# A change to a kernel

A Trainium2 kernel in raw Bass. Each change is traced through the code before it is run; then its result is given, and at the end why.

## The inputs

From the reference program:

~~~python
D_MODEL = 1024
BATCH = 1
SEQ = 128
DEPTH = 2
DEC_BATCH = 1
DEC_SEQ = 256
PAST_LEN = 128
GRID_W = 64
D_CONV = 512
CONV_K = 31
N_HEADS = 8
QK_NOPE = 64
QK_ROPE = 32
QK_DIM = QK_NOPE + QK_ROPE
V_DIM = 64
Q_LORA = 256
KV_LORA = 128
N_GROUPS = 4
EXPERTS_PER_GROUP = 4
N_EXPERTS = N_GROUPS * EXPERTS_PER_GROUP
TOP_K_IN_GROUP = 2
D_EXPERT = 256
ROPE_BASE = 10000.0
Q_BLOCK = 128
EPS = 1e-6
IN_W = 2 * D_CONV + Q_LORA + KV_LORA + QK_ROPE + 2 * D_MODEL
kernel_name = 'hybrid_conv_mla_hmoe_diffusion_step'
~~~

The reference program's inputs, by name, type and shape:

~~~text
x_prompt: float32 [1, 128, 1024]
x_sample: float32 [1, 256, 1024]
cache_ckv: float32 [1, 2, 128, 128]
cache_krope: float32 [1, 2, 128, 32]
c: float32 [1, 1024]
c_ctx: float32 [1024]
w_ada: float32 [2, 1024, 6144]
b_ada: float32 [2, 6144]
norm1: float32 [2, 1024]
w_in: float32 [2, 1024, 3488]
q_lora_norm: float32 [2, 256]
w_uq: float32 [2, 256, 768]
kv_lora_norm: float32 [2, 128]
w_ukv: float32 [2, 128, 1024]
q_norm: float32 [2, 96]
k_norm: float32 [2, 96]
w_o: float32 [2, 512, 1024]
conv_dw: float32 [2, 31, 512]
conv_dw_b: float32 [2, 512]
conv_ln_g: float32 [2, 512]
conv_ln_b: float32 [2, 512]
w_pw2: float32 [2, 512, 1024]
w_out: float32 [2, 1024, 1024]
norm2: float32 [2, 1024]
w_group: float32 [2, 1024, 4]
b_group: float32 [2, 4]
w_expert: float32 [2, 1024, 16]
b_expert: float32 [2, 16]
w1: float32 [2, 16, 1024, 256]
w3: float32 [2, 16, 1024, 256]
w2: float32 [2, 16, 256, 1024]
~~~

## The kernel

This version passes the check below. Parts that the changes do not touch are left out, as marked.

~~~python
from contextlib import ExitStack
import numpy as np
import concourse.bass as bass
from concourse import mybir
F32 = mybir.dt.float32
I32 = mybir.dt.int32
F32R = mybir.dt.float32r
ALU = mybir.AluOpType
ACT = mybir.ActivationFunctionType
AX_X = mybir.AxisListType.X
P = 128
LAYERS = 2
# ... lines 13 to 51 left out
def pre_stream(l):
    ada = iter([("ada", n) for n in range(ADA_FIRST, ADA_UNITS)])
    if l == 0:
        out = []
        for b in range(FIRST_STEPS):
            out += [("first", b), ("first", FIRST_STEPS + b)]
# ... lines 58 to 63 left out
    else:
        out = [next(ada) for _ in range(ADA_AHEAD)] + [("lat", 0), ("lat", 1), next(ada)]
        for c in range(KC):
            out += [("glu", c), next(ada)]
        out += [("uq", 0), ("ukv", 0)]
    for c in range(KD):
        out += [("gate", c)] + [next(ada) for _ in range(GATE_ADAS[l][c])]
    nxt = iter(range(ADA_FIRST))
    for name in ("wo", "pw2"):
        for c in range(2):
            out += [(name, c), ("next", next(nxt))]
    for c in range(4):
        out.append(("wout", c))
        out += [("next", next(nxt)) for _ in range(NEXT_WOUT[c])]
    assert not list(nxt)
    return out
PRE = [[e for e in pre_stream(l) if l < LAYERS - 1 or e[0] != "next"] for l in range(LAYERS)]
PRE_AT = [{e: n for n, e in enumerate(units)} for units in PRE]
PRE_UNITS = [len(units) for units in PRE]
PRE_BASE = [sum(PRE_UNITS[:l]) for l in range(LAYERS + 1)]
PAIR = 2
PAIRS = GROUPS // PAIR
PAIR_EXPERTS = PAIR * EPG
PAIR_UNITS = 3 * PAIR_EXPERTS
SPLIT = [e for e in PRE[0] if e[0] in ("lat", "glu", "gate", "wo", "pw2", "wout")]
SPLIT_AT = {e: n for n, e in enumerate(SPLIT)}
PRE_SPLITS = len(SPLIT)
EARLY_SPLITS = SPLIT_AT[("wo", 0)]
MOE_PLACES = 4
def place_of(n):
    if SPLIT_AT[("gate", 0)] <= n < EARLY_SPLITS:
        return (n - SPLIT_AT[("gate", 0)]) % 2
    return (n - EARLY_SPLITS + 2) % 3 if n >= EARLY_SPLITS else n % 3
def pair_stream():
    out = [("up", 0, 0), ("up", 0, 1)]
    for e in range(PAIR_EXPERTS - 1):
        out += [("up", e + 1, 0), ("up", e + 1, 1), ("down", e, 0)]
    return out + [("down", PAIR_EXPERTS - 1, 0)]
STREAM = pair_stream()
STREAM_AT = {e: n for n, e in enumerate(STREAM)}
_FIELDS = [("b_ada", 48), ("norm1", KD), ("norm2", KD), ("dw", KC * TAPS), ("dw_b", KC), ("ln_g", KC),
           ("ln_b", KC), ("q_lora", QL // P), ("kv_lora", 1), ("q_norm", QK), ("k_norm", QK),
           ("route_b", GROUPS + EXPERTS), ("route_w", KD * (GROUPS + EXPERTS)),
           ("cache_ckv", PAST), ("cache_kr", ROPE)]
FIELD = {}
NPAR = 0
for _n, _w in _FIELDS:
    FIELD[_n] = (NPAR, NPAR + _w)
    NPAR += _w
NR = GROUPS + EXPERTS
C_ID, C_ONE, C_TRI, C_SLOT, C_FOLD, C_ROPE, C_ORD, C_ADA = 0, 128, 256, 384, 512, 544, 544 + 64, 544 + 68
NCONST = C_ADA + 16
CONV_DIAG = 2 * KD - 3
CONV_PARTS = KD
QUAD = 32
QUADS = P // QUAD
CONV_GLU = [0, 8, 8, 10]
CONV_GATES = [12, 6, 6, 6, 6, 6, 6, 9]
BACK_BANKS = (2, 3, 6, 7, 0, 1, 4, 5)
BACK_EARLY = 3
QUARTERS = 4
def pair_steps(last):
    out = [("split", 3), ("split", 4), ("gate", 0), ("split", 5), ("turn", 0), ("split", 6)]
    for e in range(1, PAIR_EXPERTS - 1):
        out += [("gate", e), ("split", 3 * e + 4)]
        if e == EPG:
            out += [("sum", 0), ("sum", 1)]
        out += [("split", 3 * e + 5), ("turn", e)]
        if e == 2:
            out.append(("places", 0))
        out.append(("split", 3 * e + 6))
    out += [("gate", PAIR_EXPERTS - 1), ("split", PAIR_UNITS + 1), ("turn", PAIR_EXPERTS - 1)]
    out += [("gather", 0), ("gather", 1), ("split", PAIR_UNITS + 2), ("sum", 2), ("sum", 3), ("gather", 2),
            ("gather", 3), ("weights", 0)]
    return [(kind, n) for kind, n in out
            if not last or kind not in ("gather", "weights") and not (kind == "split" and n >= PAIR_UNITS)]
def adas_after(l, kind, c):
    n = PRE_AT[l][(kind, c)] + 1
    out = []
    while n < PRE_UNITS[l] and PRE[l][n][0] in ("ada", "next"):
        out.append(PRE[l][n])
        n += 1
# ... lines 146 to 151 stand in the diff
WEIGH_LAG = 6
STEPS = SCORES + WEIGH_LAG
PROBS = 7
TURNED = 4
SCORE_BANKS = (0, 1, 2)
TURN_BANKS = (3, 4, ADA_BANK)
WO_AHEAD = {SCORES: 0, SCORES + 2: 1, SCORES + 4: 2, STEPS - 1: 3}
def score_of(i):
    p, t, a = i // (2 * TT), i % (2 * TT) // 2, i % 2
    return 2 * p + a, t
def attention_steps():
    out = []
    for i in range(STEPS):
        if i < SCORES:
            out.append(("scores", i))
        if 0 <= i - TURN_LAG < SCORES:
            out.append(("turn", i - TURN_LAG))
        n = i - WEIGH_LAG
        if n >= 0 and n % 2:
            out.append(("weigh", n // 2))
        if i in WO_AHEAD:
            out.append(("wo", WO_AHEAD[i]))
    return out
def pre_jobs():
    jobs = []
    def add(name, index, taker, bank=None):
        if bank is None:
            bank = add.next
            add.next = (add.next + 1) % add.banks
        jobs.append((name, index, bank, taker))
    add.next, add.banks = 0, ADA_BANK
    add("ss", 0, "act")
    for t in range(TT):
        add("lat", t, "dve", 4 + t)
    for c in range(KC):
        add("glu_a", c, "dve")
        add("glu_b", c, "act")
        if c == LATT_AFTER:
            for n in range(3):
                add("latT", n, "dve")
    for j in range(QUADS):
        add("cpart", j, "act")
    for j in range(2 * TT):
        add("q", j, "act")
    for t in range(KT):
        add("k", t, "act")
        add("v", t, "act")
    add("csum", 0, "act")
    for c in range(KD):
        add("gate", 2 * c, "act")
        add("gate", 2 * c + 1, "act")
    add("mean", 0, "dve")
    for h in range(H):
        add("qT", h, "act")
    add("var", 0, "act")
    for h in range(H):
        add("kT", h, "act")
    for kind, n in attention_steps():
        if kind == "scores":
            add("s", n, "act", SCORE_BANKS[n % 3])
        elif kind == "turn":
            add("pT", n, "act" if n % 2 else "dve", TURN_BANKS[n % 3])
        elif kind == "weigh" and n % TT == TT - 1:
            add("oT", n // TT, "dve", 5 + n // TT % 2)
    add.next, add.banks = 0, ADA_BANK
    for c in range(KD):
        add("wo", c, "dve")
    add("srow", 0, "act")
    for c in range(KD):
        add("pw2", c, "dve")
    for c in range(KD):
        add("wout", c, "dve", c % 2)
        if 1 <= c <= HROW_EARLY:
            add("hrow", c - 1, "dve", 5 + (c - 1) % 2)
    add("lrow", 0, "act", 2)
    add("ss", 1, "act", 3)
    add("lg", 0, "dve", 4)
    for c in range(HROW_EARLY, KD):
        add("hrow", c, "dve", 5 + c % 2 if c < KD - 1 else 0)
    add("rank", 0, "dve", 3)
    return jobs
JOBS = pre_jobs()
JOB = {(n, i): k for k, (n, i, _, _) in enumerate(JOBS)}
FULL_JOBS = [j for j in JOBS if j[0] != "o"]
FULL = {(n, i): k for k, (n, i, _, _) in enumerate(FULL_JOBS)}
TAKEN = {}
for _who in ("act", "dve"):
    for _k, (_n, _i, _, _) in enumerate([j for j in JOBS if j[3] == _who]):
# ... lines 240 to 244 left out
def build(nc, wpre, wmoe, x0, cond, par_in, const_in, x_out, ckv_out, kr_out):
    ctx = ExitStack()
    with ctx:
        def sem(name):
            return ctx.enter_context(nc.semaphore(name))
# ... lines 250 to 268 left out
        const = place("const", NCONST)
# ... lines 270 to 289 left out
        rounds, before = counts[0:1, 0:LAYERS], counts[0:1, LAYERS:2 * LAYERS + 1]
# ... lines 291 to 409 left out
        ps = ctx.enter_context(nc.psum_tensor("ps", [P, 8, 512], F32))
        ident = const[:, C_ID:C_ID + P]
        ones = const[:, C_ONE:C_ONE + P]
        tri = const[:, C_TRI:C_TRI + P]
        slot_no = const[:, C_SLOT:C_SLOT + P]
        fold = const[:, C_FOLD:C_FOLD + QUAD]
        rope = const[:, C_ROPE:C_ROPE + 64].rearrange("p (t s a f) -> p t s a f", t=2, s=2, a=2)
        order4 = const[:, C_ORD:C_ORD + 4]
# ... lines 418 to 429 left out
        raw_used = sem("raw_used")
# ... lines 431 to 501 left out
        x_moe = sem("x_moe")
# ... lines 503 to 536 left out
        def ps_of(name, index=0):
            return ps[:, JOBS[JOB[(name, index)]][2], :]
# ... lines 539 to 557 left out
        def _(sp):
            sp.dma_start(cond_sb[:, :, :], cond).then_inc(loaded, 16)
            sp.dma_start(const[:, :], const_in).then_inc(loaded, 16)
# ... lines 561 to 575 left out
                    elif l > 0:
                        sp.wait_ge(split_lo, base + (n - SLOTS + 2))
                    sp.dma_start(slot(pre_slot(l, n)), wpre[PRE_BASE[l] + n]).then_inc(w_landed[pre_slot(l, n)], 16)
                def experts(i, pair, layers_first=False):
                    split_base = splits_before(sp, l, i)
                    for m in range(PAIR_UNITS):
                        at = moe_slot(l, m)
                        if layers_first and m < SLOTS:
                            wait_read(PRE_UNITS[l] - SLOTS + m)
                        else:
                            sp.wait_ge(split_lo, split_base + (PRE_SPLITS + m - SLOTS + 2))
                        sp.dma_start(slot(at), wmoe[l, pair, m]).then_inc(w_landed[at], 16)
                experts(done, 0, layers_first=True)
                for pair in range(1, PAIRS):
                    experts(done + pair, pair)
                sp.wait_ge(routed, l + 1)
                n = passes(sp, l)
                with sp.If(n > 1):
                    with sp.Fori(1, n) as p:
                        with sp.Fori(0, PAIRS) as pair:
                            experts(done + p * PAIRS + pair, pair)
                with sp.Else():
                    pass
            total = rounds_before(sp, LAYERS)
            for c in range(0, KD, 2):
                sp.wait_ge(x_moe, total * KD + (c + 2))
                sp.dma_start(x_out[:, c:c + 2, :], x[:, c:c + 2, :]).then_inc(x_stored, 16)
            sp.wait_ge(x_stored, 16 * KD // 2)
            sp.wait_ge(ckv_stored, 32 * LAYERS)
        @block.gpsimd
        def _(pool):
            pool.dma_start(par, par_in[0]).then_inc(par_loaded, 16)
            for l in range(LAYERS):
                pool.wait_ge(squares_added, l + 1)
                settle(pool)
                nc.gpsimd.memset(u[:, :, :], 0.0).then_inc(u_cleared, 1)
                pool.wait_ge(par_loaded, l * 16 + 16)
                pool.wait_ge(loaded, 32)
                nc.gpsimd.tensor_tensor(conv_diag, fold.unsqueeze(1).broadcast_to([P, TAPS, QUAD]),
                                        dw[:, 0, :].unsqueeze(2).broadcast_to([P, TAPS, QUAD]), ALU.mult
                                        ).then_inc(taps_spread, 1)
                wait_taken(pool, l, "latT", 2)
                pool.dma_start(ckv_out[l], ckvT[:, 0:CTX]).then_inc(ckv_stored, 16)
                pool.dma_start(kr_out[l], kr[:, 0, :]).then_inc(ckv_stored, 16)
                for i in range(SCORES):
                    n = CTX if score_of(i)[1] == 0 else LAT + PAST
                    pool.wait_ge(sums_inverted, l * SCORES + (i + 1))
                    nc.gpsimd.tensor_scalar(probs[i % PROBS][:, 0:n], probs[i % PROBS][:, 0:n], row_sum[:, i:i + 1], None,
                                            ALU.mult).then_inc(probs_scaled, 1)
                if l < LAYERS - 1:
                    pool.wait_ge(routed, l + 1)
                    pool.dma_start(par, par_in[l + 1]).then_inc(par_loaded, 16)
        @block.tensor
        def _(pe):
            mm = nc.tensor.matmul
            held = []
            def first(ins):
                if held:
                    ins.then_inc(held.pop(0), 1)
                return ins
            def transposes(out, srcs):
                for n, src in enumerate(srcs):
                    m = nc.tensor.transpose(out[:, n * P:(n + 1) * P], src, ident)
                    if n == 0 and len(srcs) > 1:
                        first(m)
                return m
            def product(out, lhs, rhs):
                n = len(lhs)
                for i in range(n):
                    m = mm(out, lhs[i], rhs[i], start=(i == 0), stop=(i == n - 1))
                    if i == 0 and n > 1:
                        first(m)
                return m
            def split_product(out, lhs, rhs, start=True, stop=True, await_chunk=None):
                n = len(lhs)
                for i, ((lh, ll), (rh, rl)) in enumerate(zip(lhs, rhs)):
                    if await_chunk is not None:
                        await_chunk(i)
                    for j, (a, b) in enumerate(((lh, rh), (lh, rl), (ll, rh))):
                        m = mm(out, a, b, start=(start and i == 0 and j == 0), stop=(stop and i == n - 1 and j == 2))
# ... lines 656 to 661 stand in the diff
                for c in range(2):
                    for j in range(4):
                        m = mm(ps[32 * j:32 * j + 32, ADA_BANK, 0:ADA_COLS], condp[:, 2 * j + c, at:at + 32], w[:, 2 * j + c, :],
                               start=(u == 0 and c == 0), stop=(u == units - 1 and c == 1))
                        if c == 0 and j == 0:
                            first(m)
                return m
            def ada_columns(batches):
                pe.wait_ge(ada_taken, batches)
                for c in range(2):
                    m = mm(ps[:, ADA_BANK, c * 32:(c + 1) * 32], ada_rows[:, c * P:(c + 1) * P], fold, start=True, stop=True)
                    if c == 0:
                        first(m)
                m.then_inc(adaT_full, 1)
            pe.wait_ge(loaded, 32)
            pe.wait_ge(condp_ready, 1)
            for l in range(LAYERS):
                done = rounds_before(pe, l)
                base = splits_before(pe, l, done)
                base16 = landed16(pe, done)
                def begin(name, index=0, source=None):
                    j = JOB[(name, index)]
                    bank = JOBS[j][2]
                    earlier = [(n, i) for n, i, b, _ in JOBS[:j] if b == bank][-1:] + ([source] if source else [])
                    last = {TAKEN[e][0]: e for e in sorted(earlier, key=lambda e: TAKEN[e][1])}
                    for e in last.values():
                        wait_taken(pe, l, *e)
                    return ps[:, bank, :]
                def raw_unit(kind, c):
                    at = PRE_AT[l][(kind, c)]
                    pe.wait_ge(w_landed[pre_slot(l, at)], base16 + turns_in(l, at))
                    return slot(pre_slot(l, at))
                def split_unit(kind, c, chunks, width=None):
                    n = SPLIT_AT[(kind, c)]
                    wait_made(pe, base, n)
                    used = chunks * width if width else UNIT
                    hi, lo = (v3(a[place_of(n)][:, 0:used], chunks) for a in (w_hi, w_lo))
                    return lambda a, b: [(hi[:, d, a:b], lo[:, d, a:b]) for d in range(chunks)]
                def pairs(hi, lo, chunks, a, b):
                    return [(hi[:, d, a:b], lo[:, d, a:b]) for d in range(chunks)]
                def first_rows(b, k):
                    if k == 0:
                        pe.wait_ge(adaT_taken, b)
                    m = ada_rows_of(raw_unit("first", k * FIRST_STEPS + b), k, 2)
                    if k == 1:
                        m.then_inc(ada_full, 1)
                    held.append(raw_used)
                def ada(entry):
                    kind, n = entry
                    first_unit, end = ADA_PARTS[kind]
                    w = raw_unit(kind, n)
                    if n == first_unit:
                        pe.wait_ge(adaT_taken, batches_before(l, kind))
                        if kind == "next":
                            wait_taken(pe, l, "pT", max(i for i in range(SCORES) if TURN_BANKS[i % 3] == ADA_BANK))
                        else:
                            pe.wait_ge(x_moe, done * KD + (BACK_BANKS.index(ADA_BANK) + 1))
                    m = ada_rows_of(w, n - first_unit, end - first_unit)
                    if n == end - 1:
                        m.then_inc(ada_full, 1)
                    held.append(raw_used)
                def square_sum():
                    out = begin("ss", 0)
                    pe.wait_ge(squares_added, l + 1)
                    mm(out[:, 0:TOK], ones, rs[:, 0:TOK], start=True, stop=True).then_inc(psum_full, 1)
                def latent(c, outs):
                    w = split_unit("lat", c // 4, 4, LAT_W)(0, LAT_W)
                    pe.wait_ge(h_ready, l * KD + (c + 1))
                    for t in range(TT):
                        m = split_product(outs[t][:, 0:LAT_W], pairs(h_hi, h_lo, KD, t * P, (t + 1) * P)[c:c + 1],
                                          w[c % 4:c % 4 + 1], start=(c == 0), stop=(c == KD - 1))
                        if c == KD - 1:
                            m.then_inc(psum_full, 1)
                    if c % 4 == 3:
                        held.append(split_used)
                if l == 0:
                    first_rows(0, 0)
                    square_sum()
                    first_rows(0, 1)
                    ada_columns(1)
                    outs = [begin("lat", t) for t in range(TT)]
                    for b in range(1, FIRST_STEPS):
                        first_rows(b, 0)
                        first_rows(b, 1)
                        ada_columns(b + 1)
                        latent(2 * b - 2, outs)
                        latent(2 * b - 1, outs)
                    latent(KD - 2, outs)
                    latent(KD - 1, outs)
# ... lines 751 to 758 stand in the diff
                        if c == LAT_ADA:
                            for e in adas_after(l, "lat", 1):
                                ada(e)
                tokens = pairs(h_hi, h_lo, KD, 0, TOK)
                for c in range(KC):
                    w = split_unit("glu", c, KD)
                    for half, name in enumerate(("glu_a", "glu_b")):
                        out = begin(name, c)
                        split_product(out[:, 0:TOK], w(half * P, (half + 1) * P), tokens).then_inc(psum_full, 1)
                    held.append(split_used)
                    for e in adas_after(l, "glu", c):
                        ada(e)
                    if c == LATT_AFTER:
                        for n in range(3):
                            out = begin("latT", n, source=("lat", TT - 1))
                            transposes(out, [cq[:, t, n * P:(n + 1) * P] if n < 2 else ckv[:, t, :] for t in range(TT)]
                                       ).then_inc(psum_full, 1)
                outs = [begin("cpart", j, source=("glu_a", 0)) for j in range(QUADS)]
                pe.wait_ge(taps_spread, l + 1)
                settle(pe)
                for tap in range(TAPS):
                    for j in range(QUADS):
                        rows, cols = slice(QUAD * j, QUAD * (j + 1)), slice(QUAD * (tap % QUADS), QUAD * (tap % QUADS + 1))
                        m = mm(outs[j][cols, 0:Z_W], conv_diag[rows, tap, :], u[rows, 0, tap:tap + Z_W],
                               start=(tap < QUADS), stop=(tap >= TAPS - QUADS))
                        if tap == TAPS - 1:
                            m.then_inc(psum_full, 1)
                w = raw_unit("uq", 0)
                for j in range(2 * TT):
                    t, half = divmod(j, 2)
                    out = begin("q", j, source=("latT", 1))
                    n = H * QK // 2
                    product(out[:, 0:n], [cqT[:, c, t * P:(t + 1) * P] for c in range(2)],
                            [w[:, c * H * QK + half * n:c * H * QK + (half + 1) * n] for c in range(2)]
                            ).then_inc(psum_full, 1)
                held.append(raw_used)
                w = raw_unit("ukv", 0)
                for t in range(KT):
                    for half, name in enumerate(("k", "v")):
                        out = begin(name, t, source=("latT", 2))
                        product(out[:, 0:512], [ckvT[:, t * P:(t + 1) * P]], [w[:, half * 512:(half + 1) * 512]]
                                ).then_inc(psum_full, 1)
                held.append(raw_used)
                out = begin("csum")
                wait_taken(pe, l, "cpart", QUADS - 1)
                for j in range(QUADS):
                    m = mm(out[QUAD * j:QUAD * (j + 1), 0:Z_W], fold, conv_parts[:, j, :], start=True, stop=True)
                m.then_inc(psum_full, 1)
                for c in range(KD):
                    w = split_unit("gate", c, KD)
                    for half in range(2):
                        out = begin("gate", 2 * c + half)
                        split_product(out[:, 0:TOK], w(half * P, (half + 1) * P), tokens).then_inc(psum_full, 1)
                    held.append(split_used)
                    for e in adas_after(l, "gate", c):
                        ada(e)
                out = begin("mean")
                pe.wait_ge(conv_done, l + 1)
                wait_taken(pe, l, "csum")
                product(out[:, 0:Z_W], [ones] * KC, [z[:, c, :] for c in range(KC)]).then_inc(psum_full, 1)
                for n, (name, tiles) in enumerate((("qT", TT), ("kT", KT))):
                    pe.wait_ge(qk_ready, l * 2 + (n + 1))
                    for hd in range(H):
                        out = begin(name, hd)
                        transposes(out[0:QK, :], [q[:, t, hd, :] if n == 0 else k[:, t, hd, :] for t in range(tiles)]
                                   ).then_inc(psum_full, 1)
                    if n == 0:
                        out = begin("var")
                        pe.wait_ge(z_squared, l + 1)
                        product(out[:, 0:Z_W], [ones] * KC, [u[:, c, HALF:HALF + Z_W] for c in range(KC)]
                                ).then_inc(psum_full, 1)
                        ada_columns(batches_before(l, "ada") + 1)
                def scores(i):
                    hd, t = score_of(i)
                    out = begin("s", i, source=("kT", hd))
                    keys = kT[0:QK, hd, 0:CTX] if t == 0 else kT[0:QK, hd, CTX:KEYS]
                    n = CTX if t == 0 else LAT + PAST
                    product(out[:, 0:n], [qT[0:QK, hd, t * P:(t + 1) * P]], [keys]).then_inc(psum_full, 1)
                def turn_probs(i):
                    hd, t = score_of(i)
# ... lines 839 to 842 left out
                    for b in range(1 if t == 0 else KT - 1):
                        m = nc.tensor.transpose(out[:, b * P:(b + 1) * P], probs[i % PROBS][:, b * P:(b + 1) * P], ident)
                    m.then_inc(psum_full, 1)
                def weigh(n):
# ... lines 847 to 851 left out
                    for b in range(blocks):
                        for a in range(2):
                            hd = 2 * p + a
                            m = mm(out[VD * a:VD * (a + 1), t * P:(t + 1) * P], v[:, k0 + b, hd * VD:(hd + 1) * VD],
# ... lines 856 to 873 left out
                    split_product(ps_of("wo", c)[:, 0:TOK], [(hi[:, a:b], lo[:, a:b])], pairs(oT_hi, oT_lo, 4, 0, TOK)[3:],
                                  start=False).then_inc(psum_full, 1)
                held.append(split_used)
                for e in adas_after(l, "wo", 0):
                    ada(e)
                def widen(name, n, rhs, await_first=None):
                    w = split_unit(name, n, len(rhs))
                    for c in range(4):
                        out = begin(name, n * 4 + c)
                        if c == 0 and await_first is not None:
                            await_first()
                        split_product(out[:, 0:TOK], w(c * P, (c + 1) * P), rhs).then_inc(psum_full, 1)
                    held.append(split_used)
                    for e in adas_after(l, name, n):
                        ada(e)
                widen("wo", 1, pairs(oT_hi, oT_lo, 4, 0, TOK))
                out = begin("srow")
                pe.wait_ge(shift_split, l + 1)
                transposes(out, [shift_flat[:, b * P:(b + 1) * P].bitcast(F32) for b in range(2)]).then_inc(psum_full, 1)
                values = pairs(cT_hi, cT_lo, KC, 0, TOK)
                widen("pw2", 0, values, lambda: pe.wait_ge(conv_act, l + 1))
                widen("pw2", 1, values)
                def turn_rows(c):
                    out = begin("hrow", c)
                    pe.wait_ge(xa_ready, l * KD + (c + 1))
                    transposes(out, [xa[:, c, t * P:(t + 1) * P] for t in range(TT)]).then_inc(psum_full, 1)
                def logit_tile(c, a, stop):
                    j = c % QUADS
                    pe.wait_ge(xa_ready, l * KD + (c + 1 if a == 0 else 1))
                    n = FIELD["route_w"][0] + c * NR
                    return mm(ps_of("lrow")[QUAD * j:QUAD * (j + 1), a:XW], par[:, n:n + QUAD], xa[:, c, a:XW],
                              start=(c < QUADS), stop=stop)
                def behind_wout(c):
                    if 1 <= c <= HROW_EARLY:
                        turn_rows(c - 1)
                    if c == 4:
                        begin("lrow")
                        for n in range(QUADS):
                            logit_tile(n, 0, False)
                    if c == 6:
                        logit_tile(4, 0, True)
                        logit_tile(5, 0, True)
                        logit_tile(7, TOK, True)
                        if l < LAYERS - 1:
                            ada_columns(batches_before(l, "next") + 1)
                tokens = pairs(h_hi, h_lo, KD, 0, TOK)
                for c in range(KD):
                    n, half = divmod(c, 2)
                    if half == 0:
                        w = split_unit("wout", n, KD)
                    out = begin("wout", c)
                    split_product(out[:, 0:TOK], w(half * P, (half + 1) * P), tokens,
                                  await_chunk=(lambda i: pe.wait_ge(merged, l * KD + (i + 1))) if c == 0 else None
                                  ).then_inc(psum_full, 1)
                    if half == 1:
                        held.append(split_used)
                        for e in adas_after(l, "wout", n):
                            ada(e)
                    behind_wout(c)
                logit_tile(6, 0, True).then_inc(psum_full, 1)
                out = begin("ss", 1)
                pe.wait_ge(sums_ready, l + 1)
                for t in range(TT):
                    first(mm(out[:, t:t + 1], rs[:, t * P:(t + 1) * P], ones[:, 0:1], start=(t == 0), stop=False))
                pe.wait_ge(sq_ready, l * 2 * KD + 2 * KD)
                for t in range(TT):
                    m = mm(out[:, t:t + 1], h[:, KD - 1, t * P:(t + 1) * P], ones[:, 0:1], start=False, stop=(t == TT - 1))
                m.then_inc(psum_full, 1)
                out = begin("lg")
                pe.wait_ge(xa_ready, l * KD + KD)
                for t in range(TT):
                    mm(out[:, t * NR:(t + 1) * NR], xa[:, KD - 1, t * P:(t + 1) * P], route_w[:, KD - 1, :],
                       start=(t == 0), stop=False)
                wait_taken(pe, l, "lrow")
                for t in range(TT):
                    mm(out[:, t * NR:(t + 1) * NR], lrow[:, t * P:(t + 1) * P], fold[:, 0:NR], start=False, stop=False)
                for st in range(2):
                    n = (TT + st) * NR
                    m = mm(out[:, n:n + NR], lrow[:, TOK + st:TOK + st + 1].broadcast_to([P, P]), fold[:, 0:NR],
                           start=False, stop=(st == 1))
# ... lines 954 to 959 stand in the diff
                mm(out[:, 0:n], tri, oh_g.rearrange("p t g -> p (t g)"), start=True, stop=False)
# ... lines 961 to 966 stand in the diff
                wait_taken(pe, l, "srow")
                if l < LAYERS - 1:
                    pe.wait_ge(adaT_taken, batches_before(l, "next") + 1)
                settle(pe)
                def gather_weights(i):
                    n = EPG + 1
                    for b in range(PAIR):
                        m = product(ps[:, 7, FE + b * n:FE + (b + 1) * n], [pick[:, t, b * P:(b + 1) * P].bitcast(F32) for t in range(TT)],
                                    [cwr[:, t, :] for t in range(TT)])
                    m.then_inc(cwg_full, 1)
                def place_sums(i):
                    pe.wait_ge(pick_ready, i * PAIR + PAIR)
                    for t in range(TT):
                        m = mm(ps[:, 3, 0:PAIR * P], rms_rows[:, t, :], pick[:, t, :], start=(t == 0), stop=(t == TT - 1))
                        if t == 0:
                            first(m)
                    m.then_inc(ind_full, 1)
                def gather(i, quarter):
                    if quarter >= 2:
                        pe.wait_ge(hg_dve, i * QUARTERS + (quarter - 1))
                    for c in range(2):
                        out = ps[:, 4 + quarter % 2, c * PAIR * P:(c + 1) * PAIR * P]
                        f = 2 * quarter + c
                        for t in range(TT):
                            for part, src in enumerate((hrow_hi, hrow_lo)):
                                mm(out, src[:, t, f * P:(f + 1) * P], pick[:, t, :],
                                   start=(c + t + part == 0), stop=False)
                    if quarter == 0:
                        pe.wait_ge(ind_taken, i + 1)
                    for c in range(2):
                        out = ps[:, 4 + quarter % 2, c * PAIR * P:(c + 1) * PAIR * P]
                        rows = slice(QUAD * quarter, QUAD * (quarter + 1))
                        m = mm(out, srow[rows, c, :], places_sum[rows, :], start=False, stop=(c == 1))
                    m.then_inc(hg_full, 1)
                def pair_round(i, leads, last):
                    mbase = pe.snap(splits_before(pe, l, i) + PRE_SPLITS)
                    nxt = pe.snap(i + 1)
                    ex0 = pe.snap(i * PAIR_EXPERTS)
                    def up(e, half):
                        m = STREAM_AT[("up", e, half)]
                        at = e // EPG * P
                        wait_made(pe, mbase, m)
                        if e == 0:
                            pe.wait_ge(hg_dve, i * QUARTERS + (2 * half + 2))
                        if half == 0:
                            if e < 2:
                                pe.wait_ge(x_moe, i * KD + (BACK_BANKS.index(2 + e) + 1))
                            else:
                                pe.wait_ge(hm_ready, ex0 + (e - 1))
                        hi, lo = v3(w_hi[m % MOE_PLACES], 4), v3(w_lo[m % MOE_PLACES], 4)
                        m = split_product(
                            ps[:, 2 + e % 2, :], [(hg_hi[:, 4 * half + d, at:at + P], hg_lo[:, 4 * half + d, at:at + P])
                                                   for d in range(4)],
                            [(hi[:, d, :], lo[:, d, :]) for d in range(4)], start=(half == 0), stop=(half == 1))
                        if half == 1:
                            m.then_inc(hid_full, 1)
                        held.append(split_used)
                    def turn(e):
                        pe.wait_ge(hm_ready, ex0 + (e + 1))
                        if e == 0:
                            pe.wait_ge(x_moe, i * KD + KD)
                        if e >= 2:
                            pe.wait_ge(hT_taken, ex0 + (e - 1))
                        transposes(ps[:, 6 + e % 2, :], [hm[:, e % 2, b * P:(b + 1) * P] for b in range(2)]
                                   ).then_inc(hT_full, 1)
                    def down(e):
                        m = STREAM_AT[("down", e, 0)]
                        wait_made(pe, mbase, m)
                        pe.wait_ge(hT_taken, ex0 + (e + 1))
                        if e == EPG:
                            pe.wait_ge(y_dve, i * (2 * PAIR) + 2)
                        hi, lo = v3(w_hi[m % MOE_PLACES], 2), v3(w_lo[m % MOE_PLACES], 2)
                        for half in range(2):
                            a, b = half * 512, (half + 1) * 512
                            m = split_product(
                                ps[:, half, :], [(hT_hi[:, e % 2, c, :], hT_lo[e % 2][:, c, :]) for c in range(2)],
                                [(hi[:, c, a:b], lo[:, c, a:b]) for c in range(2)],
                                start=(e % EPG == 0), stop=(e % EPG == EPG - 1))
                        m.then_inc(w2_done, 1)
                        held.append(split_used)
                    def back(c, b):
                        if b == 1 and c in (0, KD // 2):
                            pe.wait_ge(y_dve, i * (2 * PAIR) + (2 + c // (KD // 2) + 1))
                        out = ps[:, BACK_BANKS[c], 0:TOK]
                        first(mm(out, y_hi[b][:, c * P:(c + 1) * P], pickT[b], start=(b == 0), stop=False))
                        m = mm(out, y_lo[b][:, c * P:(c + 1) * P], pickT[b], start=False, stop=(b == PAIR - 1))
# ... lines 1053 to 1059 left out
                    for e in range(PAIR_EXPERTS):
# ... lines 1061 to 1063 left out
                        if e == 1:
                            for b in range(PAIR):
                                transposes(ps[:, 4 + b, :], [pick[:, t, b * P:(b + 1) * P].bitcast(F32) for t in range(TT)]
# ... lines 1067 to 1084 left out
                    for c in range(BACK_EARLY, KD):
                        bank = BACK_BANKS[c]
                        if not last and bank in (7, 4, 5):
                            if bank == 7:
                                pe.wait_ge(cwg_taken, nxt + 1)
                            else:
                                pe.wait_ge(hg_dve, nxt * QUARTERS + (bank - 1))
# ... lines 1092 to 1105 left out
        def _(act):
# ... lines 1107 to 1119 left out
            for l in range(LAYERS):
# ... lines 1121 to 1280 left out
                def gathered(i, quarter):
                    act.wait_ge(hg_full, i * QUARTERS + (quarter + 1))
                    af(hg_hi[:, 2 * quarter:2 * quarter + 2, :], v3(ps[:, 4 + quarter % 2, :], 2), ACT.Copy
                       ).then_inc(hg_hi_done, 1)
                def sums_placed(i):
                    act.wait_ge(ind_full, i + 1)
                    af(places_sum, ps[:, 3, 0:PAIR * P], ACT.Copy).then_inc(ind_taken, 1)
# ... lines 1288 to 1295 left out
                def pair_round(i, last):
# ... lines 1297 to 1299 left out
                    def places(_):
                        for b in range(PAIR):
                            act.wait_ge(pickT_full, i * PAIR + (b + 1))
                            af(pickT[b], ps[:, 4 + b, 0:TOK], ACT.Copy).then_inc(pickT_taken, 1)
                    def silu(e):
# ... lines 1305 to 1309 left out
                        af(hs[:, e % 2, :], ps[:, 2 + e % 2, 0:FE], ACT.Silu, scale=cwg[:, e // EPG, EPG:EPG + 1]).then_inc(silu_done, 1)
                    def hT(e):
# ... lines 1312 to 1314 left out
                        af(hT_hi[:, e % 2, :, :], v3(ps[:, 6 + e % 2, 0:FE], 2), ACT.Copy).then_inc(hT_hi_done, 1)
                    def total(n):
                        b, half = divmod(n, 2)
                        act.wait_ge(w2_done, ex0 + (b + 1) * EPG)
                        af(y_hi[b][:, half * 512:(half + 1) * 512], ps[:, half, :], ACT.Copy).then_inc(y_hi_done, 1)
# ... lines 1320 to 1342 left out
        def _(dve):
# ... lines 1344 to 1367 left out
            def ada_copy(batches):
                dve.wait_ge(ada_full, batches)
                copy(ada_rows, ps[:, ADA_BANK, 0:ADA_COLS]).then_inc(ada_taken, 1)
            def ada_finish(batches, out, bias, units):
                dve.wait_ge(adaT_full, batches)
                src = ps[:, ADA_BANK, 0:64].rearrange("p (c u s) -> p c u s", c=2, s=2)[:, :, 0:units, :]
# ... lines 1374 to 1376 left out
            def first_finish(b):
                dve.wait_ge(adaT_full, b + 1)
                src = ps[:, ADA_BANK, 0:64].rearrange("p (c u s) -> p c u s", c=2, s=2)[:, :, 0:2, :]
                out = mod[:, 0:2 * ADA_FIRST, :].rearrange("p (k b c) s -> p b c k s", k=2, c=2)[:, b]
                bias = const[:, C_ADA:C_ADA + 2 * ADA_FIRST].rearrange("p (k b c) -> p b c k", k=2, c=2)[:, b]
# ... lines 1382 to 1384 left out
            for l in range(LAYERS):
# ... lines 1386 to 1460 left out
                def conv_taps(chunks, n):
                    for _ in range(n):
# ... lines 1463 to 1622 left out
                chain(vs(shift_flat, const[:, 0:KD * SHIFT_ROWS], 0.0, None, ALU.mult))
# ... lines 1624 to 1701 left out
                mark(vs(rms_flat, const[:, 0:TT * P], 0.0, None, ALU.mult))
# ... lines 1703 to 1759 left out
                def weighed(i):
                    dve.wait_ge(cwg_full, i + 1)
                    copy(cwg, ps[:, 7, FE:FE + PAIR * (EPG + 1)].rearrange("p (b n) -> p b n", b=PAIR)).then_inc(cwg_taken, 1)
                def gathered(i, quarter):
                    dve.wait_ge(hg_hi_done, i * QUARTERS + (quarter + 1))
                    lower(hg_lo[:, 2 * quarter:2 * quarter + 2, :], v3(ps[:, 4 + quarter % 2, :], 2),
# ... lines 1766 to 1772 left out
                def pair_round(i, pair, last):
# ... lines 1774 to 1776 left out
                    def gated(e):
# ... lines 1778 to 1782 left out
                        stt(hm[:, e % 2, :], hs[:, e % 2, :], cwg[:, e // EPG, e % EPG:e % EPG + 1], ps[:, 2 + e % 2, FE:2 * FE],
                            ALU.mult, ALU.mult).then_inc(hm_ready, 1)
                    def hT(e):
                        dve.wait_ge(hT_hi_done, ex0 + (e + 1))
                        lower(hT_lo[e % 2], v3(ps[:, 6 + e % 2, 0:FE], 2), hT_hi[:, e % 2, :, :]
                              ).then_inc(hT_taken, 1)
                    def places(_):
# ... lines 1790 to 1792 left out
                    def total(n):
# ... lines 1794 to 1796 left out
                        lower(y_lo[b][:, lo512:hi512], ps[:, half, :], y_hi[b][:, lo512:hi512]).then_inc(y_dve, 1)
# ... lines 1798 to 1804 left out
                    for c, bank in enumerate(BACK_BANKS):
                        dve.wait_ge(back_full, i * KD + (c + 1))
                        for st, (a, b) in enumerate(((0, CTX), (CTX, TOK))):
                            m = stt(x[:, c, a:b], ps[:, bank, a:b], mod[:, 40 + c, st:st + 1], x[:, c, a:b],
# ... lines 1809 to 1836 left out
def _pre_units(w, l):
# ... lines 1838 to 1843 left out
    by = {"lat": np.concatenate([_unit(latent[:, n]) for n in range(2)]), "glu": _fold(glu, 256),
          "gate": _fold(w_in[:, i3:], 256), "uq": _unit(_fold(w["w_uq"][l], H * QK)[0]), "ukv": _unit(ukv),
          "pw2": _fold(w["w_pw2"][l], 512), "wo": _fold(w["w_o"][l], 512), "wout": _fold(w["w_out"][l], 256),
          "ada": _fold(w["w_ada"][l], ADA_COLS), "first": _fold(w["w_ada"][l], ADA_COLS), "next": _fold(w["w_ada"][(l + 1) % LAYERS], ADA_COLS)}
# ... lines 1848 to 1856 left out
def _params(w, l):
# ... lines 1858 to 1870 left out
    return np.concatenate([parts[n] for n, _ in _FIELDS], axis=1)
# ... lines 1872 to 1906 left out
~~~

## The check

Each version is built for the chip and then run in the instruction-level simulator with its race detector on. The run must end, and the outputs must be finite and agree with the reference within bounds. A version can fail by a data race, a semaphore race, a deadlock, NaN or inf, wrong values, a read of memory that it has not written, or a refusal by the build. The simulator fills memory that was never written with NaN and refuses most reads of bytes that still belong to an earlier tile. The race detector takes semaphore waits and drains, with what follows from them, as order. Queue order serves between TensorE's matmuls and transposes, except in the row-tile case below; on another engine it does not order a compute instruction's write after an earlier compute instruction's read, whatever the distance. It also counts as data races, when nothing orders them, two engines on one PSUM bank and 32-partition quadrant, reads included; two matmuls from different row tiles of one tiling mode into one bank and quadrant; and two Pool instructions in which different Q7 cores both read or both write the same 16 partitions, the cores being counted from each operand's start partition. A wait on an engine's compute instruction covers its earlier compute instructions. Most reads of SBUF or PSUM bytes last written under another tensor's name are refused, padding included.

## Change 1, to the kernel above

~~~diff
--- before.py
+++ after.py
@@ -146,6 +146,7 @@
     return out
 LATT_AFTER = 2
 HROW_EARLY = 5
+BUSY_BANK = 1
 SHIFT_ROWS = 32
 SCORES = H * TT
 TURN_LAG = 4
@@ -656,6 +657,9 @@
                         if i == 0 and j == 0:
                             first(m)
                 return m
+            def stay_busy(bank, n):
+                for _ in range(n):
+                    first(mm(ps[:, bank, :], ident, const[:, 0:512], start=True, stop=True))
             def ada_rows_of(w, u, units):
                 w = v3(w, KD)
                 at = COND_AT - 2 * u
@@ -751,8 +755,10 @@
                 else:
                     for e in PRE[l][:ADA_AHEAD - 1]:
                         ada(e)
+                    stay_busy(BACK_BANKS[1], 4)
                     square_sum()
                     ada(PRE[l][ADA_AHEAD - 1])
+                    stay_busy(BACK_BANKS[1], 4)
                     outs = [begin("lat", t) for t in range(TT)]
                     for c in range(KD):
                         latent(c, outs)
@@ -954,6 +960,7 @@
                 m.then_inc(psum_full, 1)
                 for c in range(HROW_EARLY, KD):
                     turn_rows(c)
+                stay_busy(BUSY_BANK, 1)
                 out = begin("rank")
                 pe.wait_ge(onehot_ready, l + 1)
                 n = TT * GROUPS
@@ -961,6 +968,7 @@
                 mm(out[:, GROUPS:n], ones, oh_sum[:, 0:TT - 1, :].rearrange("p t g -> p (t g)"), start=False, stop=True)
                 mm(out[:, n:n + GROUPS], ones, oh_sum[:, TT - 1, :], start=True, stop=True).then_inc(psum_full, 1)
                 assert not held
+                stay_busy(BUSY_BANK, 4)
                 pe.wait_ge(routed, l + 1)
                 n = passes(pe, l)
                 wait_taken(pe, l, "rank")
~~~

### Trace

1. The hunks, in order:
- A module constant `BUSY_BANK = 1`.
- A helper `stay_busy(bank, n)`: n matmuls of `ident` with `const[:, 0:512]` into `ps[:, bank, :]`, each offered to `first`, which may attach one held increment.
- In the layer-1 branch, four such matmuls into `BACK_BANKS[1]` before `square_sum()`, and four more after the next `ada`.
- One into bank 1 after the last `turn_rows`, before `begin("rank")`.
- Four into bank 1 after `assert not held`, before the `routed` wait.

2. Operands. `ident` is `const[:, 0:128]`, so the stationary operand is 128 by 128. The moving operand is 512 columns and ends at C_FOLD = 512, inside NCONST. The output is 512 fp32, exactly one 2 KiB bank. Both operands are slices of one tensor, so their dtypes match. The bytes come from `sp.dma_start(const[:, :], const_in)`; `pe.wait_ge(loaded, 32)` precedes the layer loop and needs both loads in full. The printed later uses of `const` only read it. Legal and initialised.

3. Held increments. Does an earlier pop break a count? In layer 1 the last `ada` of the first loop appends `raw_used`. Formerly the following `ada` popped it, as `square_sum` has no `first`; now the first busy matmul does. The list has one entry, so matmuls 2 to 4 carry nothing. The same holds after `ada(PRE[l][ADA_AHEAD - 1])`. TensorE matmuls complete in program order, as the Trainium skill's TensorE page states, so the increment still follows the matmuls that read the slot. Totals are unchanged. Before `rank` the helper can only shorten the list, so `assert not held` still holds, and the four after it find it empty.

4. Bank 3 at the start of layer 1. `BACK_BANKS = (2, 3, 6, 7, 0, 1, 4, 5)`, so index 1 is bank 3. The last layer-0 round writes it through `back(1, b)`, and DVE reads it in `stt(x[:, c, a:b], ps[:, bank, a:b], ...)`. Is that read ordered before the busy matmul? The helper itself has no wait. The first `ada` unit does: `pe.wait_ge(x_moe, done * KD + (BACK_BANKS.index(ADA_BANK) + 1))`. The value line of ADA_BANK is left out, but jobs cycle through banks 0 to ADA_BANK-1 and, apart from the `pT` jobs placed in ADA_BANK itself, are placed explicitly up to 6, which fits 7. The index is then 3 and the wait is `done * 8 + 4`, covering c = 0..3, with bank 3 at c = 1. ADA_AHEAD is also left out; the loop `PRE[l][:ADA_AHEAD - 1]` reaches that unit if it is at least 2, which its form suggests.

5. Other readers of bank 3 are `sums_placed` on ScalarE, and silu and gated for odd experts. In the round they precede the back product into the same bank, whose DVE read the `x_moe` wait covers. The next job in bank 3, counting from `ss` = 0, `glu_a` 0 = 1, `glu_b` 0 = 2, is `glu_a` 1, written by TensorE with `start=True`: queue order, K = 128 on both sides, no row tiles involved. No one reads the busy result.

6. Bank 1 before `rank`. After attention the cycle restarts: `wo` takes 0..6 and 0, `srow` takes 1, `pw2` takes 2,3,4,5,6,0,1,2, and `wout` c takes c % 2. The last owner is therefore `wout` 7, taken by DVE. Later jobs avoid bank 1: `lrow` 2, `ss` 3, `lg` 4, `hrow` 5, 6 and finally 0, `rank` 3. No `begin` waits for `wout` 7. Can the busy matmul overrun its reader?

7. `turn_rows(7)` runs `pe.wait_ge(xa_ready, l * KD + (c + 1))`, that is 8 in layer 0 and 16 in layer 1. The lines that make `xa` are left out, but chunk 7 of `xa` feeds the router after the residual, so it must be computed from what DVE read out of `wout` 7. The `sq_ready` wait for all chunks before the last matmuls of `ss` 1 points the same way. The read is ordered before the matmul through data, so there is no conflict.

8. Bank 1 after `rank`. Only TensorE has written it since the first busy matmul. Its next writer is `down`, half 1, with `start=(e % EPG == 0)`, which clears and overwrites; `total` reads only after `w2_done`. Stale contents do not enter a sum. No new wait exists, so no cycle can form.

9. The riskiest access is the unguarded write to bank 1 over `wout` 7, closed by the `xa_ready` wait in `turn_rows(7)`; next is bank 3, closed by the `x_moe` wait in `ada`. Both rest partly on unprinted lines that fit. The forecast is that the version passes.

Verdict before the run: it passes the check (chance of passing: 88 in 100).

### Result

The version passed the check. It also gave the right result on a Trainium2 chip.

## Why change 1 passed

A near version failed with a data race:

~~~text
PsumBankConflict: PSUM bank conflict (core 0): PE WRITE(ps) and the earlier DVE READ(ps) both use PSUM bank 1, partitions 0-31, and nothing orders them: the earlier instruction is DVE instruction #612 and engine PE is only synchronized with DVE instructions through #608.
[cut]
~~~

From that version to this one:

~~~diff
--- before.py
+++ after.py
@@ -756,8 +756,8 @@
                     for e in PRE[l][:ADA_AHEAD - 1]:
                         ada(e)
-                    stay_busy(BUSY_BANK, 4)
+                    stay_busy(BACK_BANKS[1], 4)
                     square_sum()
                     ada(PRE[l][ADA_AHEAD - 1])
-                    stay_busy(BUSY_BANK, 4)
+                    stay_busy(BACK_BANKS[1], 4)
                     outs = [begin("lat", t) for t in range(TT)]
                     for c in range(KD):
~~~

The place that could most easily break is the first `stay_busy` in layer 1, because the helper waits for nothing. What protects it is the wait in the first `ada` unit: `pe.wait_ge(x_moe, done * KD + (BACK_BANKS.index(ADA_BANK) + 1))`. With ADA_BANK = 7, which the job table implies though its value is left out, the index is 3. The wait therefore covers chunks 0 to 3, in banks 2, 3, 6 and 7. `BACK_BANKS[1]` is bank 3, chunk 1, so DVE's `stt` reads of it are finished.

The near version used bank 1, which is `BACK_BANKS[5]`: the same wait stops two chunks short. The message agrees. PE is synchronized through DVE #608 and the conflicting read is #612. At two `stt` per chunk, #608 is likely the last read of chunk 3 and #612 the second read of chunk 5.

The deciding rule is in the PSUM skill page and the message: two engines may not touch one bank and quadrant without order, reads included. The later bank 1 fillers follow `turn_rows(7)`, whose `xa_ready` wait comes after `wout` 7 was consumed, likely, since the lines making `xa` are left out. The passing version also gave the right result on the chip; the near version on a chip is not run.

The trace in hindsight. The forecast was right. Step 4 decided it: bank 3 is chunk 1, and the inherited `x_moe` wait of `done * 8 + 4` covers chunks 0 to 3. Step 4 rested on the left-out values of ADA_BANK and ADA_AHEAD; the near message, with PE ordered through #608 and four DVE instructions short of the read, fits the first as 7 and shows order with DVE already in place before the filler. Step 7 inferred from left-out lines that `xa` chunk 7 follows DVE's read of `wout` 7; the pass with the race detector on supports that order, without printing the lines.

To carry over. When filler matmuls write a PSUM bank without a wait of their own, take the waits already passed on TensorE that cover the banks' readers, not just the last one, convert their counts into the banks they cover, and check that the chosen bank is among them.
